# Two-layer transformer trunk with windowed attention, rotary grouped-query attention, gated projections

A Trainium2 kernel in Tile, and a series of changes to it. Each change is traced through the code, then its result is given.

`mixer_a` runs windowed attention over 16 heads, `dense_phase(0)` applies an output projection and a gated projection to the residual, `mixer_b` runs rotary grouped-query attention, and `dense_phase(1)` closes the second layer. Activations live in `HTh` and `HTl` as a high and a low part, so TensorE forms products from split operands into PSUM while ScalarE and VectorE evacuate them. The residual sits in `XR[0]` and `XR[1]`, one for each 512 tokens, and weights stream through the queue `WQ`. `Later` objects hold callbacks for a number of ticks, and `rest` holds the normalisation steps of one group, which are popped between the parts of the next; what remains after `dense_phase(0)` is handed to `mixer_b` as `pend`. Under `tc.manual_schedule()` each engine gets its work in the order of the code, and Tile adds the semaphores and gives tiles their slots.

## The inputs

The reference program's inputs, by name, type and shape:

~~~text
x: float32 [1, 1024, 1024]
p: float32 [2, 1, 1024, 256]
norm_g: float32 [2, 1024]
a_w_in: float32 [1, 1024, 4096]
a_rpb: float32 [1, 16, 15, 31]
a_w_out: float32 [1, 1024, 1024]
b_w_in: float32 [1, 1024, 2560]
b_q_norm: float32 [1, 64]
b_k_norm: float32 [1, 64]
b_w_out: float32 [1, 1024, 1024]
ple_norm_g: float32 [2, 1024]
ple_w_gate: float32 [2, 1024, 1024]
ple_w_proj: float32 [2, 256, 1024]
final_norm_g: float32 [1024]
~~~

## The kernel

This version passes the check below. Parts that the changes do not touch are left out, as marked.

~~~python
import math
from contextlib import ExitStack
import numpy as np
import concourse.bass as bass
import concourse.tile as tile
from concourse import mybir
from concourse._compat import with_exitstack
from concourse.masks import make_identity
F32 = mybir.dt.float32
F32R = mybir.dt.float32r
BF16 = mybir.dt.bfloat16
I32 = mybir.dt.int32
AF = mybir.ActivationFunctionType
ALU = mybir.AluOpType
AX = mybir.AxisListType
PSUM = bass.MemoryType.PSUM
DRAM = bass.MemoryType.DRAM
NT = 8
KC = 8
D = 1024
HD = 64
NH = 16
EPS = 1e-6
BIG = 1e30
WSLOTS = 4
CA = (1.0, 0.5, 1.25, 1.0, 0.75)
CB = (1.25, 1.0, 2.0, 0.5, 1.0)
CN = (1.5, 0.0, 1.0, 1.0, 1.5)
DG, DR, DQ, DY, NP = 1, 2, 2, 1, 8
KT, KN = 2, 4
DO = (2, 3)
DD = ((3, 2), (3, 2))
DT = (5, 2)
FIN = (4, 4)
HOLD = 2
DP = 1
KD, KS = 3, 4
QD = (2, 5, 8)
QS_AT = 5
QO = (4, 6)
AGE, LAG = 3, 3
YS = (11, 11)
YLOAD_A, YLOAD_B = 1, 118
OPEN3 = 5
TAGS_A = [("th", 512, 2), ("tb", 640, 2), ("th", 512, 2), ("G", 512, 3)]
TAGS_B = [("th", 512, 2)]
# ... lines 47 to 63 left out
UNIT = {n: i for i, n in enumerate(weight_units())}
def tokens(a):
    return a.reshape(16, 8, 8, -1).transpose(1, 0, 2, 3).reshape(8, 128, -1)
def untokens(a):
    return a.reshape(8, 16, 8, -1).transpose(1, 0, 2, 3).reshape(1024, -1)
def lay_out(inp):
    g = {k: np.asarray(v) for k, v in inp.items()}
    W = np.empty((len(UNIT), 128, 1024), np.float32)
    def put(keys, cols, per):
        blk = cols.reshape(cols.shape[0] // 128, 128, -1).transpose(1, 0, 2)
        for u, key in enumerate(keys):
            W[UNIT[key]] = blk[:, u * per:(u + 1) * per].reshape(128, -1)
# ... lines 76 to 122 left out
    def swap(v):
        return v.reshape(2, 2, 16)[:, ::-1].reshape(64)
# ... lines 125 to 131 left out
def trunk(ctx, tc, x, xT, wts, bias, gains, hgains, mask, rope, out):
    nc = tc.nc
    sync, act, dve, pool, pe = nc.sync, nc.scalar, nc.vector, nc.gpsimd, nc.tensor
    glob = ctx.enter_context(tc.tile_pool(name="glob", bufs=1))
    wp1 = ctx.enter_context(tc.tile_pool(name="wp1", bufs=WSLOTS))
    stg = ctx.enter_context(tc.tile_pool(name="stg", bufs=2))
    dram = ctx.enter_context(tc.tile_pool(name="dram", bufs=1, space=DRAM))
    ctx.enter_context(tc.manual_schedule())
    ident = glob.tile([128, 128], F32, name="ident")
    make_identity(nc, ident)
    neghalf = glob.tile([128, 32], F32, name="neghalf")
    pool.memset(neghalf, -0.5)
    HTh = glob.tile([128, NT, KC, 128], F32R, name="HTh")
    HTl = glob.tile([128, NT, KC, 128], F32R, name="HTl")
    GN = glob.tile([128, 5, 8], F32, name="GN")
    rt = glob.tile([128, 8], F32, name="rt")
    R = glob.tile([128, 1024], F32, name="R")
    xD = dram.tile([8, 128, 1024], F32, name="xD")
    yD = [[dram.tile([NT, 128, 8, 128], F32, name=f"yD{l}{c}") for c in "hl"] for l in range(2)]
    ppD = [dram.tile([8, 128, 1024], F32, name=f"ppD{l}") for l in range(2)]
    def bcast(ap, offset, n, parts=128):
        return bass.AP(tensor=ap.tensor, offset=ap.offset + offset, ap=[[0, parts], [1, n]])
    class Weights:
        def __init__(self):
# ... lines 156 to 161 left out
            self.alloc = {1: lambda: [wp1.tile([128, 1024], F32R, name=f"w{c}1") for c in "hl"]}
# ... lines 163 to 168 left out
        def stage(self, force=False, most=2):
            if not force and self.clock - self.last < self.lag:
                return
            while self.staged < len(self.q) and self.staged < self.split + most:
                key, pid = self.q[self.staged]
                s = stg.tile([128, 1024], F32, name="wstage")
                sync.dma_start(s, wts[UNIT[key]])
                self.st[key] = (s, self.clock)
                self.staged += 1
        def pump(self, force=False):
            self.clock += 1
            self.settle()
# ... lines 181 to 221 left out
    WQ = Weights()
# ... lines 223 to 238 left out
    def load_y(l, t):
        for d, src in zip((HTh, HTl), yD[l]):
            act.dma_start(d[:, t, 0:7].bitcast(F32), src[t, :, 0:7])
# ... lines 242 to 252 left out
    class Later:
        def __init__(self):
            self.l = []
        def add(self, n, f):
            self.l.append([n, f])
        def tick(self):
            for e in list(self.l):
                e[0] -= 1
                if e[0] <= 0:
                    self.l.remove(e)
                    e[1]()
        def flush(self):
            for e in self.l:
                e[1]()
            self.l = []
    post = Later()
    def mm(ps, a, b, first, last):
        pe.matmul(ps, a, b, start=first, stop=last, skip_group_check=True)
# ... lines 271 to 274 left out
    def rsqrt_ops(dst, ms, wk):
        return [lambda: pool.tensor_tensor(dst, ms, neghalf[:, :dst.shape[1]], ALU.pow)]
    def pulse():
        WQ.pump()
        post.tick()
    def mix(att, dense, lead=0, hold=0):
        for f, _ in dense[:lead]:
            f()
# ... lines 283 to 299 left out
    def chunks(n, size):
        return [(i, min(i + size, n)) for i in range(0, n, size)]
# ... lines 302 to 306 left out
            def f(k0=k0, k1=k1):
                if k0 == 0:
                    st["ps"] = alloc()
                wh, wl = WQ.get(key)
                rh = HTh[:, 4 * hf:4 * hf + 4]
                rl = HTl[:, 4 * hf:4 * hf + 4]
                for k in range(k0, k1):
                    c = slice(k * 128, (k + 1) * 128)
                    split3(st["ps"], wh[:, c], wl[:, c], rh[:, :, k, :], rl[:, :, k, :], k == 0, k == KC - 1)
                if k1 == KC:
                    if release:
                        WQ.done(*release)
                    evac(st["ps"])
# ... lines 320 to 328 left out
            def f(k0=k0, k1=k1):
                if k0 == 0:
                    st["ps"] = alloc()
                for k in range(k0, k1):
                    wh, wl = WQ.get(keys[k // per])
                    c = slice((k % per) * ncol, (k % per + 1) * ncol)
                    split3(st["ps"], HTh[:, t, k, :], HTl[:, t, k, :], wh[:, c], wl[:, c], k == 0, k == nk - 1)
                if k1 == nk:
                    if release:
                        WQ.done(*release)
                    evac(st["ps"])
            items.append((f, 3 * (ncol / 2.4 + 3) * (k1 - k0)))
        return items
    def put(src, gi, hf, k, eng=None):
        ts = slice(4 * hf, 4 * hf + 4)
        src = src.rearrange("p (t c) -> p t c", t=4)
        g = GN[:, gi, k:k + 1]
        act.activation(HTh[:, ts, k, :], src, AF.Copy, scale=g)
        dve.scalar_tensor_tensor(HTl[:, ts, k, :], src, g, HTh[:, ts, k, :], op0=ALU.mult, op1=ALU.subtract)
# ... lines 348 to 353 left out
    def head_end(sb, h, hf, rs, Ops, ylive, layer, gg, talloc):
        pair = h // 2
        b = (h % 2) * 64
        if h % 2 == 0:
            Y = sb.tile([128, 512], F32, name="Y", bufs=2)
            rb = sb.tile([128, 512], F32, name="rb", bufs=2)
            r8 = sb.tile([128, 8], F32, name="r8", bufs=4)
# ... lines 361 to 365 left out
        def rows():
            r8T = sb.tile([128, 32], F32, name="r8T", bufs=2)
            dve.transpose(r8T.rearrange("p (a c) -> p a c", a=4), r8[:, None].to_broadcast([128, 4, 8]))
            rD = dram.tile([8, 128], F32, name="rD", bufs=4)
# ... lines 370 to 404 left out
        G = gg.pop((pair, hf))
        del ylive[pair, hf]
        def fin_last():
# ... lines 408 to 415 left out
            dve.tensor_tensor(HTl[:, ts, 7, :], y3, HTh[:, ts, 7, :], ALU.subtract)
        def fin():
            yhi, ylo = rb.bitcast(F32R), Y.bitcast(F32R)
            def store(c, src):
# ... lines 420 to 429 left out
    def gate_items(key, pair, hf, alloc, sb, gg):
        def evac(ps):
            th = sb.tile([128, 512], F32, name="th", bufs=2)
            G = sb.tile([128, 512], F32, name="G", bufs=3)
# ... lines 434 to 440 left out
    def pp_items(l, alloc, sb, tags):
        items = []
        for hf in range(2):
            for cc, th in [(cc, th) for cc in range(4) for th in range(2)]:
                def f(hf=hf, cc=cc, th=th):
                    ps = alloc()
                    wh, wl = WQ.get(("pp", l, hf))
                    for u in range(2):
                        ph, pl = WQ.get(("pt", l, u))
                        c = slice(u * 512 + cc * 128, u * 512 + (cc + 1) * 128)
                        s = slice(th * 512, (th + 1) * 512)
                        split3(ps, wh[:, c], wl[:, c], ph[:, s], pl[:, s], u == 0, u == 1)
                    tag, width, n = tags[(2 * cc + th) % len(tags)]
                    o = sb.tile([128, width], F32, name=tag, bufs=n)[:, :512]
                    act.activation(o, ps, AF.Copy, scale=0.5)
                    post.add(DP, lambda: sync.dma_start(ppD[l][4 * hf + cc, :, th * 512:(th + 1) * 512], o))
                    if cc == 3 and th == 1:
                        WQ.done(("pp", l, hf))
                        if hf == 1:
                            WQ.done(("pt", l, 0), ("pt", l, 1))
                items.append((f, 1300.0))
        return items
    def mixer_a():
        with ExitStack() as es:
            one = es.enter_context(tc.tile_pool(name="aone", bufs=1))
            pd = es.enter_context(tc.tile_pool(name="apd", bufs=2, space=PSUM))
            psS = es.enter_context(tc.tile_pool(name="aps", bufs=2, space=PSUM))
            psT = es.enter_context(tc.tile_pool(name="apt", bufs=2, space=PSUM))
            psO = es.enter_context(tc.tile_pool(name="apo", bufs=2, space=PSUM))
            sb = es.enter_context(tc.tile_pool(name="asb", bufs=2))
            V = one.tile([128, NT, 4, 128], F32R, name="V")
            MK = one.tile([128, 5, 128], F32, name="MK")
            def dalloc():
                return pd.tile([128, 512], F32, name="d")
            def valloc():
                return pd.tile([128, 512], F32, name="d")[:, :256]
            gg, ylive = {}, {}
            QS, KA, KB, TB, RS, SP, OP = {}, {}, {}, {}, {}, {}, {}
            later = Later()
            US = [None]
# ... lines 481 to 497 left out
            def qk_evac(h, hf):
                def evac(ps):
                    if hf == 0:
                        QS[h] = qkp.tile([128, 1024], F32R, name="QS")
                        KA[h] = qkp.tile([128, 1024], F32R, name="KA")
                        KB[h] = qkp.tile([128, 1024], F32R, name="KB")
# ... lines 504 to 506 left out
                    raw = sb.tile([128, 512], F32, name="th", bufs=2)
                    dve.tensor_tensor(raw, ps, R[:, s], ALU.mult)
                    def one():
                        act.activation(qs[lo, s], raw[lo], AF.Copy, scale=-0.125)
                        act.activation(ka[hi, s], raw[hi], AF.Copy)
# ... lines 512 to 528 left out
            def bias_in(h):
                u = sb.tile([128, 16, 24], F32, name="u", bufs=1)
                sync.dma_start(u, bias[h].rearrange("p (r c) -> p r c", r=16))
                return u
            def table(h, u):
                tb = sb.tile([128, 640], F32, name="tb").rearrange("p (k c) -> p k c", k=5)
# ... lines 535 to 541 left out
            def f_S(h, j):
                k0, k1 = near(j)
                n = (k1 - k0 + 1) * 128
                ps = psS.tile([128, 512], F32, name="s")
                qt = QS[h][:, j * 128:(j + 1) * 128]
                ks = slice(k0 * 128, (k1 + 1) * 128)
                mm(ps[:, :n], qt, KA[h][:, ks], True, False)
                mm(ps[:, :n], qt, KB[h][:, ks], False, True)
                if j == 0:
                    RS[h] = sb.tile([128, 8], F32, name="rs", bufs=3)
                    tb = TB[h][:, 2:5:2]
                elif j == NT - 1:
                    tb = TB[h][:, 0:3:2]
                else:
                    tb = TB[h][:, 1:4]
                sp = sb.tile([128, 384], F32, name="sp", bufs=3)
                mn = sb.tile([128, 1], F32, name="mn", bufs=3)
                dve.tensor_tensor_reduce(out=sp[:, :n].rearrange("p (k c) -> p k c", c=128),
                                         in0=ps[:, :n].rearrange("p (k c) -> p k c", c=128), in1=tb,
                                         scale=1.0, scalar=1e38, op0=ALU.add, op1=ALU.min, accum_out=mn)
                SP[h, j] = (sp, mn)
            def f_E(h, j):
                k0, k1 = near(j)
                n = (k1 - k0 + 1) * 128
                sp, mn = SP[h, j]
                act.activation(sp[:, :n], sp[:, :n], AF.Exp, bias=mn, scale=-1.0, accum_out=RS[h][:, j:j + 1])
            def f_T(h, j):
                k0, k1 = near(j)
                m = k1 - k0 + 1
                sp, _ = SP.pop((h, j))
                ps = psT.tile([128, 4, 128], F32, name="t")
                for i in range(m):
                    pe.transpose(ps[:, i], sp[:, i * 128:(i + 1) * 128], ident)
                f0 = k0 * 3 + (j - k0 + 1)
                sl = slice(f0, f0 + 2 * m - 1, 2)
                act.activation(PTh[:, sl], ps[:, :m], AF.Copy)
                dve.tensor_tensor(PTl[:, sl], ps[:, :m], PTh[:, sl], ALU.subtract)
            def talloc():
                return psT.tile([128, 4, 128], F32, name="t")
            def f_AV(h, kb):
                if kb == 0:
                    OP[h] = [None, None]
                j0, j1 = near(kb)
                for hf in range(2):
                    a, b = max(j0, 4 * hf), min(j1, 4 * hf + 3)
                    if a > b:
                        continue
                    first = OP[h][hf] is None
                    if first:
                        OP[h][hf] = psO.tile([128, 512], F32, name="o")
                    o = OP[h][hf][:, (a - 4 * hf) * 128:(b + 1 - 4 * hf) * 128]
                    s0 = kb * 3 + a - kb + 1
                    sl = slice(s0, s0 + b - a + 1)
                    last = kb == (4 if hf == 0 else 7)
                    mm(o, V[:, kb, h % 4], PTh[:, sl], first, False)
                    mm(o, V[:, kb, h % 4], PTl[:, sl], False, last)
                    if last:
                        fin = head_end(sb, h, hf, RS[h][:, 4 * hf:4 * hf + 4], OP[h][hf], ylive, 0, gg, talloc)
                        if fin:
                            later.add(FIN[0], fin)
            e2 = es.enter_context(ExitStack())
            ini = e2.enter_context(tc.tile_pool(name="ini", bufs=1))
            stat = one.tile([128, 8], F32, name="stat")
            XT = [[ini.tile([128, 2, 512], F32, name=f"XT{hf}{i}") for i in range(4)] for hf in range(2)]
            xin = e2.enter_context(tc.tile_pool(name="xin", bufs=4))
            X = {}
            def load_t(hf, i):
                sync.dma_start(XT[hf][i], xT[2 * i:2 * i + 2, :, hf * 512:hf * 512 + 512].rearrange("k p t -> p k t"))
            def load(t):
                X[t] = xin.tile([128, D], F32, name="X")
                sync.dma_start(X[t], x[t])
            def square(t):
                junk = ini.tile([128, D], BF16, name="junk")
# ... lines 615 to 669 left out
            banks = [psS.tile([128, 512], F32, name="s") for _ in range(2)]
# ... lines 671 to 680 left out
            qkp = es.enter_context(tc.tile_pool(name="qkp", bufs=2))
            ptp = es.enter_context(tc.tile_pool(name="ptp", bufs=1))
            PTh = ptp.tile([128, NT * 3, 128], F32R, name="PTh")
            PTl = ptp.tile([128, NT * 3, 128], F32R, name="PTl")
# ... lines 685 to 689 left out
            WQ.alloc[3] = lambda: [qkp.tile([128, 1024], F32R, name=n) for n in ("KA", "KB")]
# ... lines 691 to 701 left out
            for h in range(NH):
                att = []
                for j in range(NT):
                    n = h * NT + j
                    def head(h=h, j=j):
                        later.tick()
                        if h + 1 < NH:
                            if j == 0:
                                US[0] = bias_in(h + 1)
                            if j == 3:
                                table(h + 1, US[0])
                    att.append((head, CA[0]))
                    att.append((lambda h=h, j=j: f_T(h, j), CA[1]))
                    if n + 1 < len(steps):
                        att.append((lambda n=n: f_E(*steps[n + 1]), CA[2]))
                    if n + 2 < len(steps):
                        att.append((lambda n=n: f_S(*steps[n + 2]), CA[3]))
                    if n >= 2:
                        att += av_and_v(*steps[n - 2])
                    if h == 15 and j >= YLOAD_A:
                        for t in ((j - YLOAD_A,) if j < NT - 1 else range(j - YLOAD_A, NT)):
                            att.append((lambda t=t: load_y(0, t), 0.0))
                    if h == 14 and j == OPEN3:
                        att.append((open3, 0.0))
                if h == NH - 1:
                    att += [(lambda: f_AV(NH - 1, NT - 2), CA[4]), (lambda: f_AV(NH - 1, NT - 1), CA[4])]
                dense = []
                if h < NH - 1:
                    dense += qk_items(h + 1)
                p = h // 2
# ... lines 732 to 735 left out
                else:
                    dense += pp_items(0, dalloc, sb, TAGS_A)
                mix(att, dense, 4 if h == 0 else 0, HOLD if h == NH - 1 else 0)
            post.flush()
            later.flush()
            WQ.cap[3] = 0
    def mixer_b(pend):
        with ExitStack() as es:
            qtp = es.enter_context(tc.tile_pool(name="qtp", bufs=3))
            vp = es.enter_context(tc.tile_pool(name="vp", bufs=3))
            kp = es.enter_context(tc.tile_pool(name="kp", bufs=3))
            one = es.enter_context(tc.tile_pool(name="bone", bufs=1))
            sb = es.enter_context(tc.tile_pool(name="bsb", bufs=2))
            pd = es.enter_context(tc.tile_pool(name="bpd", bufs=1, space=PSUM))
            psS = es.enter_context(tc.tile_pool(name="bps", bufs=2, space=PSUM))
            psT = es.enter_context(tc.tile_pool(name="bpt", bufs=2, space=PSUM))
            psO = es.enter_context(tc.tile_pool(name="bpo", bufs=1, space=PSUM))
            PTh = one.tile([128, NT, 256], F32R, name="PTh")
            PTl = one.tile([128, NT, 256], F32R, name="PTl")
            def dalloc():
                if pro[0]:
                    pro[1] += 1
                    if pro[1] % 2 == 0:
                        return psO.tile([128, 512], F32, name="o")
                return pd.tile([128, 512], F32, name="d")
            gg, ylive = {}, {}
            KA, KB, V, QT, QST, P, RS, OP = {}, {}, {}, {}, {}, {}, {}, {}
            later = Later()
            pro = [False, 0]
            def qalloc():
                pro[1] += 1
                if pro[0] and pro[1] % 2 == 0:
                    return psO.tile([128, 512], F32, name="o")[:, :256]
                return pd.tile([128, 512], F32, name="d")[:, :256]
            def rope_in(dst, raw, tab, eng):
                nh = raw.shape[1] // 64
                t2 = sb.tile([128, 256], F32, name="t2", bufs=1)[:, :nh * 64]
# ... lines 773 to 782 left out
            def load_tab(kind, t):
                tab = sb.tile([128, 2, 64], F32, name="tab", bufs=2)
                sync.dma_start(tab, ropeD[kind, t])
                return tab
            def sumsq(ps, nh, ss):
                t1 = sb.tile([128, 256], F32, name="t1", bufs=1)[:, :nh * 64]
# ... lines 789 to 792 left out
            def finish_norm(ss, tiles):
                wk = sb.tile([128, 96], F32, name="wk", bufs=1)
                ops = [lambda: dve.tensor_scalar(ss, ss, 1.0 / HD, EPS, op0=ALU.mult, op1=ALU.add)]
                ops += rsqrt_ops(ss, ss, wk)
                per = -(-len(ops) // (2 if pro[0] else NP))
                at = DR
                for i in range(0, len(ops), per):
                    post.add(at, lambda i=i: [f() for f in ops[i:i + per]])
                    at += 1
                for raw, rs in tiles:
                    post.add(at, lambda raw=raw, rs=rs: scale_tile(raw, rs))
                    at += 0 if pro[0] else 1
            def scale_tile(raw, rs):
                nh = rs.shape[1]
                r3 = raw.rearrange("p (h d) -> p h d", h=nh)
                pool.tensor_tensor(r3, r3, rs[:, :, None].to_broadcast([128, nh, 64]), ALU.mult)
            def q_items(g, eng):
                keys = [("bq", g, 0), ("bq", g, 1)]
                items = []
                st = {}
                for t in range(NT):
                    def evac(ps, t=t):
                        if t % 4 == 0:
                            QT[g, t // 4] = qtp.tile([128, 4, 256], F32, name="qt")
                        if t == 0:
                            st["ss"] = sb.tile([128, 32], F32, name="ss")
                        tab = st.pop("tab")
                        raw = QT[g, t // 4][:, t % 4]
                        act.activation(raw, ps, AF.Copy, scale=rt[:, t:t + 1])
                        red = sumsq(raw, 4, st["ss"][:, 4 * t:4 * t + 4])
                        def rot():
                            red()
                            rope_in(raw, raw, tab, eng)
                        post.add(DR, rot)
                        us = normed(t)
                        if us:
                            finish_norm(st["ss"][:, 4 * us[0]:4 * t + 4],
                                        [(QT[g, u // 4][:, u % 4], st["ss"][:, 4 * u:4 * u + 4]) for u in us])
                    def alloc(t=t):
                        st["tab"] = load_tab(0, t)
                        return qalloc()
                    items += proj_N(keys, t, 256, alloc, evac, release=keys if t == NT - 1 else ())
                return items
            def k_stack(i, raw, hf):
                ps = psT.tile([128, 4, 128], F32, name="t")
# ... lines 838 to 840 left out
                kr = sb.tile([128, 512], F32, name="th")
# ... lines 842 to 855 left out
            def kv_items(i, eng):
                keys = [("bkv", i, 0), ("bkv", i, 1)]
                items = []
                st = {}
                for t in range(NT):
                    def evac(ps, t=t):
                        if t == 0:
                            st["raw"] = qtp.tile([128, NT, 128], F32, name="qt")
                            for j in range(2):
                                V[2 * i + j] = vp.tile([128, NT, 128], F32R, name="V")
                                KA[2 * i + j] = kp.tile([128, 1024], F32R, name="KA")
                                KB[2 * i + j] = kp.tile([128, 1024], F32R, name="KB")
                            st["ss"] = sb.tile([128, 32], F32, name="ss")[:, :16]
                        tab = st.pop("tab")
                        raw = st["raw"]
                        kv = sb.tile([128, 512], F32, name="th")[:, :256]
                        act.activation(kv, ps, AF.Copy, scale=rt[:, t:t + 1])
                        red = sumsq(kv[:, :128], 2, st["ss"][:, 2 * t:2 * t + 2])
                        vs = []
                        for j in range(2):
                            v = V[2 * i + j][:, t]
                            c = kv[:, 128 + 64 * j:192 + 64 * j]
                            act.activation(v[:, :64], c, AF.Copy)
                            vs.append((v, c))
                        def rot():
                            red()
                            rope_in(raw[:, t], kv[:, :128], tab, eng)
                            for v, c in vs:
                                eng.tensor_tensor(v[:, 64:], c, v[:, :64], ALU.subtract)
                        post.add(DR, rot)
                        us = normed(t)
                        if us:
                            finish_norm(st["ss"][:, 2 * us[0]:2 * t + 2],
                                        [(raw[:, u], st["ss"][:, 2 * u:2 * u + 2]) for u in us])
                    def alloc(t=t):
                        st["tab"] = load_tab(1, t)
                        return qalloc()
                    items += proj_N(keys, t, 256, alloc, evac, release=keys if t == NT - 1 else ())
                for hf in range(2):
                    items.append((lambda hf=hf: k_stack(i, st["raw"], hf), 450.0))
                return items
            def q_stack(pair, hf):
                g = pair // 2
                ps = psT.tile([128, 4, 128], F32, name="t")
                c = slice((pair % 2) * 128, (pair % 2) * 128 + 128)
                for t in range(4):
                    pe.transpose(ps[:, t], QT[g, hf][:, t, c], ident)
                raw = sb.tile([128, 512], F32, name="th")
                act.activation(raw, ps.rearrange("p t c -> p (t c)"), AF.Copy)
                for j in range(2):
                    own, oth = slice(64 * j, 64 * j + 64), slice(64 - 64 * j, 128 - 64 * j)
                    qs = sb.tile([128, 512], F32R, name="QS", bufs=3)
                    QST[2 * pair + j, hf] = qs
                    def high(qs=qs, own=own, oth=oth):
                        act.activation(qs[own], raw[own], AF.Copy)
                        post.add(DQ, lambda: dve.tensor_tensor(qs[oth], raw[own], qs[own], ALU.subtract))
                    if pro[0]:
                        high()
                    else:
                        post.add(QO[j], high)
            WQ.alloc[3] = lambda: [kp.tile([128, 1024], F32R, name=n) for n in ("KA", "KB")]
            steps = [(2 * p + j, hf, t) for p in range(8) for hf in range(2) for j in range(2) for t in range(4)]
            def f_S(h, hf, t):
                g = h // 4
                ps = psS.tile([128, 1024], F32, name="s")
                qt = QST[h, hf][:, t * 128:(t + 1) * 128]
                for kk, kt in enumerate((KA[g], KB[g])):
                    for c in range(2):
                        mm(ps[:, c * 512:(c + 1) * 512], qt, kt[:, c * 512:(c + 1) * 512], kk == 0, kk == 1)
                if t == 0:
                    RS[h, hf] = sb.tile([128, 4], F32, name="rs", bufs=3)
                mn = sb.tile([128, 1], F32, name="mn", bufs=3)
                dve.tensor_reduce(mn, ps, axis=AX.X, op=ALU.min)
                P[h, hf, t] = (ps, mn)
            def f_E(h, hf, t):
                ps, mn = P[h, hf, t]
                p = sb.tile([128, 1024], F32, name="P")
                act.activation(p, ps, AF.Exp, bias=mn, scale=-1.0, accum_out=RS[h, hf][:, t:t + 1])
                P[h, hf, t] = p
            def f_T(h, hf, t):
                p = P.pop((h, hf, t))
                c = slice((t % 2) * 128, (t % 2) * 128 + 128)
                for b in range(2):
                    ps = psT.tile([128, 4, 128], F32, name="t")
                    for i in range(4):
                        k = 4 * b + i
                        pe.transpose(ps[:, i], p[:, k * 128:(k + 1) * 128], ident)
                    ks = slice(4 * b, 4 * b + 4)
                    act.activation(PTh[:, ks, c], ps, AF.Copy)
                    dve.tensor_tensor(PTl[:, ks, c], ps, PTh[:, ks, c], ALU.subtract)
            def talloc():
                return psO.tile([128, 512], F32, name="o").rearrange("p (t c) -> p t c", t=4)
            def f_AV(h, hf, t):
                if t == 1:
                    OP[h, hf] = psO.tile([128, 512], F32, name="o")
                o = OP[h, hf][:, (t - 1) * 128:(t + 1) * 128]
                for k in range(NT):
                    mm(o, V[h // 4][:, k], PTh[:, k], t == 1 and k == 0, False)
                for k in range(NT):
                    mm(o, V[h // 4][:, k], PTl[:, k], False, t == 3 and k == NT - 1)
                if t == 3:
                    fin = head_end(sb, h, hf, RS[h, hf], OP.pop((h, hf)), ylive, 1, gg, talloc)
                    if fin:
                        later.add(FIN[1], fin)
            pro[0] = True
            kv, qi = kv_items(0, dve), q_items(0, dve)
            glue = lambda f: (f, 0.0)
            pre = kv[:-2] + qi[:6] + kv[-2:-1] + qi[6:10] + kv[-1:] + qi[10:14]
            fill = qi[14:] + [d for hf in range(2) for d in gate_items("bg", 0, hf, dalloc, sb, gg)]
            pre += [glue(lambda: q_stack(0, 0))] + fill[:5]
            pre += [glue(lambda: f_S(*steps[0]))] + fill[5:6] + [glue(lambda: f_E(*steps[0]))] + fill[6:7]
            pre += [glue(lambda: f_S(*steps[1]))] + fill[7:]
            for i, d in enumerate(pre):
                d[0]()
                for _ in range(2 if i < 2 else 1):
                    if pend:
                        pend.pop(0)(lambda: psT.tile([128, 4, 128], F32, name="t"))
                pulse()
            assert not pend
            pro[0] = False
            for g in range(4):
                att = []
                for n in range(32 * g, 32 * g + 32):
                    h, hf, t = steps[n]
                    av = n >= 2 and n % 2 == 0
                    w = CB if av else CN
                    att.append((later.tick, w[0]))
                    if av:
                        att.append((lambda n=n: f_AV(*steps[n - 1]), w[1]))
                    te = [(lambda n=n: f_T(*steps[n]), w[2])]
                    if n + 1 < len(steps):
                        te.append((lambda n=n: f_E(*steps[n + 1]), w[3]))
                    if n % 2 == 0:
                        te.reverse()
                    att += te
                    if n + 2 < len(steps):
                        att.append((lambda n=n: f_S(*steps[n + 2]), w[4]))
                    m = n + QS_AT
                    if m % 8 == 0 and m < len(steps):
                        hn, fn, _ = steps[m]
                        att.append((lambda hn=hn, fn=fn: q_stack(hn // 2, fn), 0.0))
                    if YLOAD_B <= n < YLOAD_B + NT:
                        att.append((lambda t=n - YLOAD_B: load_y(1, t), 0.0))
                if g == 3:
                    att.append((lambda: f_AV(*steps[-1]), CB[1]))
                def gates(p):
                    return [i for hf in range(2) for i in gate_items("bg", p, hf, dalloc, sb, gg)]
# ... lines 1003 to 1005 left out
                if g < 3:
                    qi = q_items(g + 1, pool)
                    kv = kv_items(1, pool) if g == 1 else [None, None]
                    dense += kv[:-2] + qi[:KS] + [k for k in kv[-2:-1] if k] + qi[KS:8] + [k for k in kv[-1:] if k] + gates(2 * g + 1) + qi[8:]
                    left = gates(2 * g + 2)
                else:
                    WQ.cap[3] = 2
                    dense += gates(2 * g + 1) + pp_items(1, dalloc, sb, TAGS_B)
                mix(att, dense, hold=HOLD if g == 3 else 0)
            post.flush()
            later.flush()
            WQ.cap[3] = 0
    def dense_phase(l):
        with ExitStack() as es:
            wp2 = es.enter_context(tc.tile_pool(name=f"wp2{l}", bufs=WSLOTS))
            XR = [es.enter_context(tc.tile_pool(name=f"xr{hf}", bufs=1)).tile([128, 8, 512], F32, name=f"XR{hf}") for hf in range(2)]
            one = es.enter_context(tc.tile_pool(name="done", bufs=1))
            sb = es.enter_context(tc.tile_pool(name="dsb", bufs=2))
            ps_d = es.enter_context(tc.tile_pool(name="dps", bufs=6, space=PSUM))
            ps_t = es.enter_context(tc.tile_pool(name="dpt", bufs=2, space=PSUM))
            rg = one.tile([128, 8], F32, name="rg")
            RG = one.tile([128, 1024], F32, name="RG")
            WQ.alloc[2] = lambda: [wp2.tile([128, 1024], F32R, name=f"w{c}2") for c in "hl"]
            WQ.cap[2] = WSLOTS
            for c in range(4):
                WQ.get(("out", l, c))
            xs = xT if l == 0 else xD
            soon = Later()
            def alloc():
                return ps_d.tile([128, 512], F32, name="d")
            def talloc():
                return ps_t.tile([128, 4, 128], F32, name="t")
            def load_x(hf, c):
                cs = slice(hf * 512, hf * 512 + 512)
                sync.dma_start(XR[hf][:, c], xs[c, :, cs])
            def sums(acc, n, ms, talloc):
                ps = talloc()
# ... lines 1043 to 1045 left out
            def take(r, dst, talloc):
# ... lines 1047 to 1049 left out
                act.activation(dst, ps[:, :n].rearrange("p t c -> p (t c)"), AF.Copy)
            rest = []
            def group(kind, ta, tb, final, to, gi):
                n = tb - ta
                w = n * 128
                hf = ta // 4
                cols = slice(ta * 128, tb * 128)
                tail = final and tb == NT
                acc = glob.tile([128, 512], F32, name="acc", bufs=2)[:, :w]
                ms = glob.tile([128, 4], F32, name="ms", bufs=2)[:, :n]
                X = XR[hf][:, :, (ta - 4 * hf) * 128:(tb - 4 * hf) * 128]
                PP, PS = {}, {}
                def load_pp(c):
                    if kind == "ple" and c < 8:
                        PP[c] = sb.tile([128, 512], F32, name="pp", bufs=3)[:, :w]
                        sync.dma_start(PP[c], ppD[l][c, :, cols])
                def square(c):
                    xr = X[:, c]
                    if c == 0:
                        act.activation(acc, xr, AF.Square)
                        return
                    sq = sb.tile([128, 512], F32, name="sq")[:, :w]
                    act.activation(sq, xr, AF.Square)
                    if tail and c == 7:
                        return sq
                    pool.tensor_tensor(acc, acc, sq, ALU.add)
                def evac(c, ps):
                    xr = X[:, c]
                    if kind == "out":
                        dve.tensor_tensor(xr, ps, xr, ALU.add)
                        soon.add(2, lambda: square(c))
                        return
                    th = sb.tile([128, 512], F32, name="th")[:, :w]
                    dve.tensor_tensor(th, ps, RG[:, cols], ALU.mult)
                    act.activation(th, th, AF.Tanh, scale=0.5)
                    def gated():
                        dve.scalar_tensor_tensor(th, th, 1.0, PP[c], op0=ALU.add, op1=ALU.mult)
                        dve.tensor_tensor(xr, th, xr, ALU.add)
                        if l == 0:
                            sync.dma_start(xD[c, :, cols], xr)
                        if tail and c == 7:
                            end(square(c))
                            return
                        square(c)
                        if final:
                            soon.add(1, lambda: act.activation(xr, xr, AF.Copy, scale=GN[:, 4, c:c + 1]))
                    if tail and c == 7:
                        soon.flush()
                        gated()
                    else:
                        soon.add(2, gated)
                def end(sq):
                    ps = talloc()
# ... lines 1103 to 1106 left out
                    dve.reduce_sum(ms, ps.rearrange("p (s t) c -> p t s c", s=2), axis=AX.XY)
                    xr = X[:, 7]
                    act.activation(xr, xr, AF.Copy, scale=GN[:, 4, 7:8])
                    roots(ms, rt[:, ta:tb])
                    ps = talloc()
# ... lines 1112 to 1119 left out
                def norm(talloc, ta=ta, tb=tb, acc=acc, n=n, ms=ms, to=to):
                    sums(acc, n, ms, talloc)
                    roots(ms, to[0][:, ta:tb])
                def turn(talloc, ta=ta, tb=tb, cols=cols, to=to):
                    take(to[0][:, ta:tb], to[1][:, cols], talloc)
                def store(cols=cols, w=w):
                    for c in range(0, 8, 2):
                        xr = X[:, c:c + 2]
                        rr = R[:, cols][:, None].to_broadcast([128, 2, w])
                        eng = pool if c == 6 else dve
                        def f(c=c, xr=xr, rr=rr, eng=eng):
                            eng.tensor_tensor(xr, xr, rr, ALU.mult)
                            sync.dma_start(out[c:c + 2, :, cols].rearrange("c p t -> p c t"), xr)
                        soon.add(1 + c, f)
                parts = [(c, i) for c in range(8) for i in range(2)]
                if kind == "out" and ta == 0:
                    parts = [(c, 0) for c in range(4)] + [(c, 1) for c in range(4)] + parts[8:]
                    load_x(0, 0)
                    load_x(0, 1)
                load_pp(0)
                load_pp(1)
                for m, (c, i) in enumerate(parts):
                    if kind == "out" and m % 2 == 0:
                        nx = m // 2 + 2
                        if nx < 8:
                            load_x(hf, nx)
                        elif hf == 0:
                            load_x(1, nx - 8)
                    if i == 0:
                        PS[c] = alloc()[:, :w]
                    key = (kind, l, c)
                    wh, wl = WQ.get(key)
                    for k in range(4 * i, 4 * i + 4):
                        cw = slice(k * 128, (k + 1) * 128)
                        split3(PS[c], wh[:, cw], wl[:, cw], HTh[:, ta:tb, k, :], HTl[:, ta:tb, k, :], k == 0, k == KC - 1)
                    if i == 1:
                        if tb == NT:
                            WQ.done(key)
                        evac(c, PS.pop(c))
                        load_pp(c + 2)
                    if tail and c == 7 and i == 1:
                        break
                    WQ.pump()
                    soon.tick()
                    if rest:
                        rest.pop(0)(talloc)
                    if l == 0 and kind == "out" and ta == 0 and m == 9:
                        rope_tables(sb)
                if tail:
                    return
                if not final:
                    for c in range(8):
                        rest.append(lambda talloc, c=c, hf=hf, gi=gi: put(XR[hf][:, c], gi, hf, c))
                    rest.insert(5, norm)
                    rest.append(turn)
                else:
                    rest.extend([lambda talloc: None, lambda talloc: None, norm, lambda talloc: None, turn, lambda talloc, f=store: f()])
            for kind in ("out", "ple"):
                final = kind == "ple" and l == 1
                to = (rg, RG) if kind == "out" else (rt, R)
                gi = 2 * l + (1 if kind == "out" else 2)
                groups = [(0, 4), (4, 6), (6, 8)] if final else [(0, 4), (4, 8)]
                for ta, tb in groups:
                    group(kind, ta, tb, final, to, gi)
            soon.flush()
            WQ.cap[2] = 0
            return rest
    def rope_tables(sb):
        hg = sb.tile([128, 512], F32, name="pp", bufs=3)
        sync.dma_start(hg[:, :256], bcast(hgains, 0, 256))
        cs = sb.tile([128, 1024], F32, name="xn", bufs=3)
        sync.dma_start(cs.rearrange("p (i t d) -> p i t d", i=2, t=NT), rope)
        for kind in range(2):
            ro = sb.tile([128, 1024], F32, name="xn", bufs=3)
            for i in range(2):
                gb = hg[:, (2 * kind + i) * 64:(2 * kind + i + 1) * 64][:, None].to_broadcast([128, NT, 64])
                s = slice(i * 512, (i + 1) * 512)
                pool.tensor_tensor(ro[:, s].rearrange("p (t d) -> p t d", t=NT),
                                   cs[:, s].rearrange("p (t d) -> p t d", t=NT), gb, ALU.mult)
            if kind == 0:
                dve.tensor_scalar(ro, ro, -0.125, None, op0=ALU.mult)
            for i in range(2):
                sync.dma_start(ropeD[kind, :, :, i].rearrange("t p d -> p t d"),
                               ro[:, i * 512:(i + 1) * 512].rearrange("p (t d) -> p t d", t=NT))
    ropeD = dram.tile([2, NT, 128, 2, 64], F32, name="ropeD")
    mixer_a()
    pend = dense_phase(0)
    mixer_b(pend)
    dense_phase(1)
NAMES = ["x", "xT", "wts", "bias", "gains", "hgains", "mask", "rope"]
def kernel(**inputs):
    import concourse.bacc as bacc
    from concourse.bass_utils import run_bass_kernel_spmd
    arrays = {n: np.ascontiguousarray(a) for n, a in lay_out(inputs).items()}
    nc = bacc.Bacc("TRN2", target_bir_lowering=False, num_devices=1, dynamic_dma_scratch_size=1024)
    aps = [nc.dram_tensor(f"in_{n}", arrays[n].shape, mybir.dt.from_np(arrays[n].dtype), kind="ExternalInput").ap()
           for n in NAMES]
    aps.append(nc.dram_tensor("out", (8, 128, 1024), F32, kind="ExternalOutput").ap())
# ... lines 1218 to 1222 left out
~~~

## The check

Each version is built for the chip and then run in the instruction-level simulator with its race detector on. The run must end, and the outputs must be finite and agree with the reference within bounds. A version can fail by a data race (a PSUM bank conflict among them), a semaphore race, a deadlock, NaN or inf, wrong values, a read of memory that it has not written, or a refusal by the build. The simulator fills memory that was never written with NaN and refuses most reads of bytes that still belong to an earlier tile. Tile gives a tile its slot at its first write; tiles of one tag take their slots in the order in which the code first writes them, while other ready work may be reordered; a deadlock over slots is found when the kernel is built.

## Change 1, to the kernel above

This one passes the check and is taken as given; later changes start from it.

~~~diff
--- before.py
+++ after.py
@@ -1094,7 +1094,6 @@
                         if final:
                             soon.add(1, lambda: act.activation(xr, xr, AF.Copy, scale=GN[:, 4, c:c + 1]))
                     if tail and c == 7:
-                        soon.flush()
                         gated()
                     else:
                         soon.add(2, gated)
~~~

## Change 2, on top of change 1

~~~diff
--- before.py
+++ after.py
@@ -1018,11 +1018,11 @@
     def dense_phase(l):
         with ExitStack() as es:
             wp2 = es.enter_context(tc.tile_pool(name=f"wp2{l}", bufs=WSLOTS))
-            XR = [es.enter_context(tc.tile_pool(name=f"xr{hf}", bufs=1)).tile([128, 8, 512], F32, name=f"XR{hf}") for hf in range(2)]
             one = es.enter_context(tc.tile_pool(name="done", bufs=1))
             sb = es.enter_context(tc.tile_pool(name="dsb", bufs=2))
             ps_d = es.enter_context(tc.tile_pool(name="dps", bufs=6, space=PSUM))
             ps_t = es.enter_context(tc.tile_pool(name="dpt", bufs=2, space=PSUM))
+            XR = [one.tile([128, 8, 512], F32, name=f"XR{hf}") for hf in range(2)]
             rg = one.tile([128, 8], F32, name="rg")
             RG = one.tile([128, 1024], F32, name="RG")
             WQ.alloc[2] = lambda: [wp2.tile([128, 1024], F32R, name=f"w{c}2") for c in "hl"]
@@ -1138,7 +1138,7 @@
                 load_pp(0)
                 load_pp(1)
                 for m, (c, i) in enumerate(parts):
-                    if kind == "out" and m % 2 == 0:
+                    if kind == "out" and m < 14 and m % 2 == 0:
                         nx = m // 2 + 2
                         if nx < 8:
                             load_x(hf, nx)
@@ -1170,7 +1170,7 @@
                     for c in range(8):
                         rest.append(lambda talloc, c=c, hf=hf, gi=gi: put(XR[hf][:, c], gi, hf, c))
                     rest.insert(5, norm)
-                    rest.append(turn)
+                    rest.insert(8, turn)
                 else:
                     rest.extend([lambda talloc: None, lambda talloc: None, norm, lambda talloc: None, turn, lambda talloc, f=store: f()])
             for kind in ("out", "ple"):
~~~

The change allocates both `XR` tiles from pool `done`, limits the `load_x` calls in the loop to `m < 14`, and puts `turn` ahead of the last `put` in `rest`. Two things are to be checked: whether `XR1`'s bytes stay untouched until the `put` calls left in `pend` have read them, and whether every `XR[hf][:, c]` chunk is loaded before `evac` adds to it.

Counted in KiB per partition from where `wp2` and later `qtp` begin, `wp2` takes 0 to 32 and `done`, now with both `XR` tiles, 32 to just over 68. `mixer_b` lays `qtp`, `vp`, `kp` and `bone` (12, 12, 24, 16) over 0 to 64, so `bsb` starts inside `done`. That pool is handed on as one block, after the last `put` in `pend` releases `XR1`.

Prologue item 1 runs `evac` for t = 0: `act.activation(kv, ps, AF.Copy, scale=rt[:, t:t + 1])` writes `th` in `bsb`. Two `put` calls precede it; six stand behind it on ScalarE, a strict FIFO by the Trainium skill (PSUM — Partial Sum Buffer). The copy waits for them, and they for it. So t = 0 keeps the one `d` slot of `bpd`; t = 1 takes `o`, and t = 2 needs `d` and never gets it.

For `ta == 0`, m = 14 gave `load_x(1, 1)`. That load is gone, a second fault, but the build meets the deadlock before any read is simulated.

Verdict: it deadlocks.

Result: the version deadlocked.

~~~text
DeadlockException: Deadlock detected!
Tile d_7041 (needed by I-7042, InstMatmult from kernel.py::270) is waiting for a slot of tag 'd' (without tag= or offset=, a tile's tag is its name) of pool 'bpd' (bufs=1); all of that tag's slots are held by d_6941.
If the tiles on a line above must be live at the same time, raise bufs= for their tag or give some of them another tag.
  line 1217, in kernel: with tile.TileContext(nc) as tc:
~~~

## Change 3, on top of change 1

~~~diff
--- before.py
+++ after.py
@@ -1138,7 +1138,7 @@
                 load_pp(0)
                 load_pp(1)
                 for m, (c, i) in enumerate(parts):
-                    if kind == "out" and m % 2 == 0:
+                    if kind == "out" and m < 14 and m % 2 == 0:
                         nx = m // 2 + 2
                         if nx < 8:
                             load_x(hf, nx)
~~~

The change adds `m < 14` to the condition under which the `out` groups prefetch chunks through `load_x`. Two things are to be checked: whether each of the eight chunks of `XR[1]` still has a `load_x` ahead of the `evac` that reads it, and whether the guard, in the group with `ta == 4`, skips only iterations that issued no load.

The `out` group with `ta == 0` has 16 parts. `load_x(0, 0)` and `load_x(0, 1)` come ahead of the loop, and even m from 0 to 10 load chunks 2 to 7 of `XR[0]`. At m = 12, nx is 8 and `load_x(1, nx - 8)` loads chunk 0 of `XR[1]`; at m = 14, nx is 9 and the same line loaded chunk 1. The guard drops that call.

With `ta == 4`, even m from 0 to 10 load chunks 2 to 7 of `XR[1]`. At m = 12 and m = 14, nx is 8 and 9 while `hf` is 1, so neither branch loads, and the guard removes nothing in this group.

Chunk 1 of `XR1` is therefore never loaded. In `dense_phase(0)`, `evac` for c = 1 runs `dve.tensor_tensor(xr, ps, xr, ALU.add)` and reads `X[:, 1]`. Those bytes still belong to an earlier tile, one of `mixer_a`, so the simulator refuses the read. On a chip, stale data of `mixer_a` would enter the residual.

Verdict: it reads memory that it has not written, or goes out of bounds.

Result: the version read memory that it had not written, or went out of bounds.

~~~text
RuntimeError: Attempt to read data for sbuf tensor XR1_5631 (id: 655) accessed memory that's potentially conflicting with
  - QS_4769 (line 501, id: 549)
~~~

## Change 4, on top of change 1

~~~diff
--- before.py
+++ after.py
@@ -967,7 +967,7 @@
             pre += [glue(lambda: f_S(*steps[1]))] + fill[7:]
             for i, d in enumerate(pre):
                 d[0]()
-                for _ in range(2 if i < 2 else 1):
+                for _ in range(5 if i < 5 else 1):
                     if pend:
                         pend.pop(0)(lambda: psT.tile([128, 4, 128], F32, name="t"))
                 pulse()
@@ -1018,11 +1018,11 @@
     def dense_phase(l):
         with ExitStack() as es:
             wp2 = es.enter_context(tc.tile_pool(name=f"wp2{l}", bufs=WSLOTS))
-            XR = [es.enter_context(tc.tile_pool(name=f"xr{hf}", bufs=1)).tile([128, 8, 512], F32, name=f"XR{hf}") for hf in range(2)]
             one = es.enter_context(tc.tile_pool(name="done", bufs=1))
             sb = es.enter_context(tc.tile_pool(name="dsb", bufs=2))
             ps_d = es.enter_context(tc.tile_pool(name="dps", bufs=6, space=PSUM))
             ps_t = es.enter_context(tc.tile_pool(name="dpt", bufs=2, space=PSUM))
+            XR = [one.tile([128, 8, 512], F32, name=f"XR{hf}") for hf in range(2)]
             rg = one.tile([128, 8], F32, name="rg")
             RG = one.tile([128, 1024], F32, name="RG")
             WQ.alloc[2] = lambda: [wp2.tile([128, 1024], F32R, name=f"w{c}2") for c in "hl"]
@@ -1138,7 +1138,7 @@
                 load_pp(0)
                 load_pp(1)
                 for m, (c, i) in enumerate(parts):
-                    if kind == "out" and m % 2 == 0:
+                    if kind == "out" and m < 14 and m % 2 == 0:
                         nx = m // 2 + 2
                         if nx < 8:
                             load_x(hf, nx)
~~~

The change runs up to five `pend` entries after each of `mixer_b`'s first five prologue items, allocates both `XR` tiles from pool `done`, and limits the loop's `load_x` calls to `m < 14`. Two things are to be checked: whether all chunks of `XR[0]` and `XR[1]` are loaded before `evac` reads them, and whether `mixer_b`'s first writes leave `XR1` intact until `pend`'s `put` calls read it.

In the `out` group with `ta == 0`, m = 12 loads chunk 0 of `XR[1]` and m = 14 loaded chunk 1, which the guard drops. The group with `ta == 4` starts at chunk 2, so `evac` would add to an unloaded chunk 1. That fault shows only when the kernel runs.

In KiB per partition from where `wp2` and later `qtp` begin, `done` now spans 32 to just over 68. `qtp`, `vp`, `kp` and `bone` (12, 12, 24, 16) end at 64, so `bsb` starts inside `done`, which is handed on as one block after `XR1`'s last reader. Item 0 is followed by `put` 0 to 4, item 1 by `norm`, `put` 5 to 7 and `turn`.

With `KN = 4`, item 1 itself runs `evac` for t = 0, whose ScalarE copy writes `th` in `bsb`. It waits for `put` 5 to 7, which stand behind it in ScalarE's strict FIFO (the Trainium skill, PSUM — Partial Sum Buffer). So t = 0 keeps the only `d` slot of `bpd`, t = 1 takes `o`, and t = 2 waits for `d` forever. The build stops there.

Verdict: it deadlocks.

Result: the version deadlocked.

~~~text
DeadlockException: Deadlock detected!
Tile d_7053 (needed by I-7054, InstMatmult from kernel.py::270) is waiting for a slot of tag 'd' (without tag= or offset=, a tile's tag is its name) of pool 'bpd' (bufs=1); all of that tag's slots are held by d_6941.
If the tiles on a line above must be live at the same time, raise bufs= for their tag or give some of them another tag.
  line 1217, in kernel: with tile.TileContext(nc) as tc:
~~~

## Change 5, on top of change 1

~~~diff
--- before.py
+++ after.py
@@ -967,9 +967,8 @@
             pre += [glue(lambda: f_S(*steps[1]))] + fill[7:]
             for i, d in enumerate(pre):
                 d[0]()
-                for _ in range(2 if i < 2 else 1):
-                    if pend:
-                        pend.pop(0)(lambda: psT.tile([128, 4, 128], F32, name="t"))
+                if pend:
+                    pend.pop(0)(lambda: psT.tile([128, 4, 128], F32, name="t"))
                 pulse()
             assert not pend
             pro[0] = False
~~~

The change runs one `pend` entry after every item of `mixer_b`'s prologue, where the first two items used to run two each. Two things are to be checked: whether each `put` into `HTh` and `HTl` for token tiles 4 to 7 is issued before the `kv_items` matmul that reads that chunk, and whether `XR1`'s bytes stay untouched by `mixer_b`'s tiles until the last `put` reads them.

`pend` holds ten entries: `put` of chunks 0 to 4, `norm`, `put` of chunks 5 to 7, `turn`. One now follows each of items 0 to 9, so chunk 3 follows item 3, chunk 4 item 4, `norm` item 5 and chunk 7 item 8. With `KN = 4` a token tile is two items, which makes t = 4 items 8 and 9. Item 8 reads chunks 0 to 3; item 9 reads chunks 4 to 7, and the last `put` is issued right ahead of it. The `evac` in item 9 reads `rt[:, t:t + 1]`, which `norm` wrote four items earlier.

In KiB per partition from where `wp2` and later `qtp` begin, `wp2` takes 32, `xr0` 16, and `xr1` lies at 48 to 64. `qtp`, `vp` and `kp` (12, 12, 24) end at 48, so `bone` lies on `xr1` and `bsb` begins at 64. `bone` holds `PTh` and `PTl`, written by `f_T`, which is first called in the loop over `g`, after `assert not pend`. The `put` after item 8 reads `XR1` intact.

Verdict: it passes the check.

Result: the version passed the check.

## Change 6, on top of change 1

~~~diff
--- before.py
+++ after.py
@@ -1170,7 +1170,7 @@
                     for c in range(8):
                         rest.append(lambda talloc, c=c, hf=hf, gi=gi: put(XR[hf][:, c], gi, hf, c))
                     rest.insert(5, norm)
-                    rest.append(turn)
+                    rest.insert(8, turn)
                 else:
                     rest.extend([lambda talloc: None, lambda talloc: None, norm, lambda talloc: None, turn, lambda talloc, f=store: f()])
             for kind in ("out", "ple"):
~~~

The change places `turn` at index 8 of `rest`, ahead of the `put` of chunk 7, instead of at the end. Two things are to be checked: whether `norm` has written `to[0]` before `turn` reads it, with `rest` empty when the entries are added, and whether the later `put` still writes chunk 7 of `HTh` and `HTl` before any matmul reads it, in `mixer_b` too.

`rest` receives eight `put` entries, `rest.insert(5, norm)` makes nine, and `rest.insert(8, turn)` gives `put` 0 to 4, `norm`, `put` 5 and 6, `turn`, `put` 7. A group has 16 parts and each pops one entry while `rest` has any, so the ten of one group are gone after m = 9 of the next, and `rest` is empty when the next ten are added. `roots(ms, to[0][:, ta:tb])` in `norm` is issued three pops before `turn` reads `to[0]`. Chunk 7's square reaches `acc` at m = 0 or in `soon.flush()`, ahead of `norm`.

The `put` of chunk 7 is the tenth pop, at m = 9 of a group whose matmuls read `HTh[:, ta:tb, k, :]` of the other token half. The written half is first read one group later, or in `mixer_b`.

The last ten entries become `pend`. Items 0 and 1 pop two each, later items one, so `norm` follows item 3, `turn` item 6 and `put` 7 item 7. With `KN = 4` a token tile is two items, and t = 4 starts at item 8, after every `put`.

Verdict: it passes the check.

Result: the version passed the check.
